# A change to a kernel

A Trainium2 kernel in Tile for eight cores. Each change is traced through the code before it is run; then its result is given, and at the end why.

## The inputs

From the reference program:

~~~python
D_MODEL = 1024
BATCH = 1
SEQ = 512
DEPTH = 1
DEC_BATCH = 1
DEC_SEQ = 1024
PAST_LEN = 128
HEAD_DIM = 64
HEADS_PER_GROUP = 8
ATTN_PATTERNS = ((128, 1), (512, 4), (2048, 16))
N_GROUPS = len(ATTN_PATTERNS)
N_ATTN_HEADS = N_GROUPS * HEADS_PER_GROUP
ATTN_WIDTH = N_ATTN_HEADS * HEAD_DIM
ATTN_OUT = HEADS_PER_GROUP * HEAD_DIM
SGU_WIDTH = D_MODEL
CHUNK = 128
SGU_GROUPS = 8
SGU_GROUP_DIM = SGU_WIDTH // SGU_GROUPS
D_FF = 4 * D_MODEL
IN_COLS = 3 * ATTN_WIDTH + 2 * SGU_WIDTH + 2 * D_MODEL
EPS = 1e-6
MASK_VALUE = -1e30
kernel_name = "gated_dilated_attn_sgu_encoder"
_drawn_inputs = setup_float32
def setup_float32(seed: int = 0) -> dict:
    key = jax.random.key(0)
    ks = jax.random.split(key, 16)
    f32 = jnp.float32
    def normal(k, shape, scale):
        return jax.random.normal(k, shape, f32) * scale
    return {
        "x_prompt": normal(ks[0], (BATCH, SEQ, D_MODEL), 1.0),
        "x_sample": normal(ks[1], (DEC_BATCH, DEC_SEQ, D_MODEL), 1.0),
        "g_mix": 1.0 + normal(ks[2], (DEPTH, D_MODEL), 0.02),
        "w_in": normal(ks[3], (DEPTH, D_MODEL, IN_COLS), D_MODEL ** -0.5),
        "w_s": normal(ks[4], (DEPTH, SGU_GROUPS, CHUNK, CHUNK), CHUNK ** -0.5),
        "b_s": 1.0 + normal(ks[5], (DEPTH, SGU_GROUPS, CHUNK), 0.02),
        "g_sgu": 1.0 + normal(ks[6], (DEPTH, SGU_WIDTH), 0.02),
        "w_branch_a": normal(ks[7], (DEPTH, ATTN_OUT, D_MODEL), ATTN_OUT ** -0.5),
        "w_branch_b": normal(ks[8], (DEPTH, SGU_WIDTH, D_MODEL), SGU_WIDTH ** -0.5),
        "w_out": normal(ks[9], (DEPTH, D_MODEL, D_MODEL), D_MODEL ** -0.5),
        "g_mlp": 1.0 + normal(ks[10], (DEPTH, D_MODEL), 0.02),
        "w_up": normal(ks[11], (DEPTH, D_MODEL, D_FF), D_MODEL ** -0.5),
        "w_down": normal(ks[12], (DEPTH, D_FF, D_MODEL), D_FF ** -0.5),
        "g_final": 1.0 + normal(ks[13], (D_MODEL,), 0.02),
    }
def setup_float32(seed=0):
    import zlib
    import numpy as np
    out = dict(_drawn_inputs(seed))
    spreads = {}
    factors = {'g_mix': 4.095, 'b_s': 29.71, 'g_sgu': 29.545, 'g_mlp': 15.338, 'g_final': 7.541}
    for name, (base, spread) in spreads.items():
        noise = np.random.default_rng([zlib.crc32(name.encode()), seed]).standard_normal(out[name].shape)
        drawn = base * np.exp(spread * noise) if base else spread * noise
        out[name] = __import__('jax').numpy.asarray(drawn.astype(out[name].dtype))
    for name, factor in factors.items():
        out[name] = (out[name] * factor).astype(out[name].dtype)
    return out
def setup_inputs():
    return {k: jnp.asarray(v).astype(jnp.bfloat16) for k, v in setup_float32(0).items()}
~~~

## The kernel

This version passes the check below. Parts that the changes do not touch are left out, as marked.

~~~python
import numpy as np
import ml_dtypes
import concourse.bass as bass
import concourse.tile as tile
from concourse import mybir
from concourse.dve_ops import TENSOR_TENSOR_REDUCE, TENSOR_TENSOR_REDUCE_ADD_MIN
from concourse.kernels.custom_comms.mesh import (
    tile_mesh_allgather_device,
    tile_mesh_alltoall_device,
)
BF = mybir.dt.bfloat16
F32 = mybir.dt.float32
# ... lines 13 to 15 left out
EPS = 1e-6
NEG = -1e30
ALL = ("core_a", "core_b", "hbm")
GRP = [list(range(8))]
AW = 1536
def input_shard_spec():
    return {
        "w_s": (None, ALL, None, None),
        "b_s": (None, ALL, None),
        "g_sgu": (None, ALL),
    }
def _tables():
    i = np.arange(128)[:, None]
    c = np.arange(256)[None, :]
    rel = np.abs(c - 64 - i)
    t256 = np.where(rel <= 64, -rel, NEG)
    q = np.arange(128)[None, :]
    d = np.abs(i - q)
    bnd = np.where(((i < 64) != (q < 64)) & (d <= 64), -d, NEG)
    g2s = np.where(i // 64 == q // 64, -d, NEG)
    g2p = np.where(i // 32 == q // 32, -d, NEG)
# ... lines 37 to 52 stand in the diff
    RB = RA + 40 * KB
    RC = RB + 53 * KB
    with tc.sbuf_pool(name="big", bufs=1) as pool, tc.psum_pool(name="ps", bufs=1) as psum:
        cur = {"r0": R0, "ra": RA, "rb": RB, "rc": RC}
        lim = {"r0": RA, "ra": RB, "rb": RC, "rc": RC + 65 * KB}
        def T(region, name, shape, dtype=BF):
            n = int(np.prod(shape[1:])) * mybir.dt.size(dtype)
            n = (n + 31) // 32 * 32
            off = cur[region]
            cur[region] += n
            assert cur[region] <= lim[region], (region, name, cur[region] - lim[region])
            return pool.tile(shape, dtype, name=name, tag=name, offset=off)
        def PS(tag, shape, dtype=F32):
# ... lines 66 to 152 stand in the diff
            s.va12 = T("rc", "va12" + name, [128, nb, 2, 128])
            s.va1b = T("rc", "va1b" + name, [128, 4, 128]) if nb == 8 else None
            s.uT = T("rc", "uT" + name, [128, n])
            s.vs = T("rc", "vs" + name, [128, nb, 128])
            s.ss = T("rc", "ss" + name, [128, nb], F32)
            s.ssg = T("r0", "ssg" + name, [128, 8, nb], F32)
            s.sg = T("rc", "sg" + name, [128, 8, 2, tok])
            s.su = T("rc", "su" + name, [128, 8, tok])
            s.sa = T("rc", "sa" + name, [64, 8, tok])
# ... lines 162 to 176 stand in the diff
        pT = [T("rc", f"pT{i}", [128, 512]) for i in range(3)]
        gt = [pf[0]]
# ... lines 179 to 206 stand in the diff
            if g == 0:
                return t[0:64, 512 * c : 512 * c + 512], None
            d = 4 if g == 1 else 16
# ... lines 210 to 216 stand in the diff
                    nc.tensor.matmul(ps[:], wt[:, k, col : col + 128], rhs(k), start=k == 0, stop=k == 7)
                return ps
            def evac(dst, g, src, eng, scale):
                out, d = order(s, g, dst, c)
                if d is not None:
                    src = src.rearrange("p (j r) -> p j r", r=d)
                if eng == "act":
                    nc.scalar.activation(out, src, ACT.Copy, scale=scale)
                else:
                    nc.vector.tensor_scalar(out, src, scale, None, ALU.mult)
            ps = mm(0)
            evac(s.q[0], 0, ps[0:64, :], "act", 0.125)
            evac(s.q[1], 1, ps[64:128, :], "dve", 0.125)
            ps = mm(128)
            evac(s.q[2], 2, ps[0:64, :], "act", 0.125)
            evac(s.k[0], 0, ps[64:128, :], "dve", 1.0)
            ps = mm(256)
            evac(s.k[1], 1, ps[0:64, :], "act", 1.0)
            evac(s.k[2], 2, ps[64:128, :], "dve", 1.0)
            ps = mm(384)
            w = 128
            nc.scalar.activation(
                res(s.vT[0:64, :], 4)[:, 128 * c : 128 * c + 128, :],
                ps[0:64, :].rearrange("p (j r) -> p j r", r=4), ACT.Copy)
            nc.vector.tensor_copy(
                res(s.vT[64:128, :], 16)[:, 32 * c : 32 * c + 32, :],
                ps[64:128, :].rearrange("p (j r) -> p j r", r=16))
# ... lines 244 to 267 stand in the diff
                nc.vector.custom_op(
                    TENSOR_TENSOR_REDUCE, out=junk[:, 0:128], in0=s.vs[:, b + j, :], in1=s.vs[:, b + j, :],
                    s0=0.0, s1=1.0, accum_out=s.ss[:, b + j : b + j + 1])
        def v_rest(s):
            nb = s.nb
            nc.vector.tensor_copy(s.va0b[0:64, :, 0:64], s.va0[64:128, 0 : nb - 1, 0:64])
            nc.vector.tensor_copy(s.va0b[64:128, :, 0:64], s.va0[0:64, 1:nb, 0:64])
            for i0 in range(0, nb, 4):
                ps = PS("at", [128, 4, 2, 64], BF)
                for i in range(4):
                    nc.tensor.transpose(ps[:, i, :, :].rearrange("p a b -> p (a b)"), s.vT[:, 128 * (i0 + i) : 128 * (i0 + i) + 128], ident[:])
                nc.vector.tensor_copy(s.va12[:, i0 : i0 + 4, :, 0:64], ps[:])
            if nb == 8:
                v = s.va12[:].rearrange("p (r h) g e -> p r h g e", h=2)
                nc.vector.tensor_copy(s.va1b[0:64, :, 0:64], v[64:128, :, 0, 0, 0:64])
                nc.vector.tensor_copy(s.va1b[64:128, :, 0:64], v[0:64, :, 1, 0, 0:64])
        def s1(s):
            nb, n = s.nb, s.n
            s.nm = T("r0", "nm" + s.name, [128, 3 * nb], F32)
            s.nmb = T("r0", "nmb" + s.name, [128, 3 * nb])
            jobs = []
            for b in range(nb):
                lo, hi = max(0, 128 * b - 64), min(n, 128 * b + 192)
                jobs.append((0, b, lo, hi, bias0[:, lo - 128 * b + 64 : hi - 128 * b + 64], b))
            for i in range(nb):
                if nb == 8:
                    r, h = i // 2, i % 2
                    lo, hi = (0, 192) if h == 0 else (64, 256)
                    off = lo - 128 * h + 64
                    jobs.append((1, i, 256 * r + lo, 256 * r + hi, bias1[:, off : off + 192], nb + i))
                else:
                    jobs.append((1, i, 128 * i, 128 * i + 128, bias1[:, 64:192], nb + i))
            for i in range(nb):
                jobs.append((2, i, 128 * i, 128 * i + 128, s.bias2[:], 2 * nb + i))
# ... lines 302 to 308 stand in the diff
                        s0=3e38, s1=-1.0, accum_out=s.nm[:, col : col + 1])
            nc.vector.tensor_copy(s.nmb[:], s.nm[:])
        def outcols(s, g, i, half):
            if g == 0:
                return [(i // 4, lambda a, i=i: a[:, 128 * (i % 4) : 128 * (i % 4) + 128], lambda p: p)]
            if g == 1:
                r, c = (i // 2, i % 2) if s.nb == 8 else (i, 0)
                return [(c, lambda a, r=r: a.rearrange("p (j r) -> p r j", r=4)[:, r, :], lambda p: p)]
            rn = 2 if s.nb == 8 else 4
            out = []
            for c in range(s.nch):
# ... lines 320 to 325 left out
        def rows(s):
            nb = s.nb
            for c in range(s.nch):
                R = []
                for g in range(3):
                    ps = PS("at", [128, 512])
                    for i in range(nb):
                        for cc, fo, fi in outcols(s, g, i, 0):
                            if cc == c:
                                col = g * nb + i
                                nc.tensor.matmul(fo(ps[:]), s.nmb[:, col : col + 1].to_broadcast([128, 128]), fi(ident[:]), start=True, stop=True)
                    R.append(ps)
                nc.scalar.activation(mrow[64:65, :], R[0][64:65, :], ACT.Copy)
                nc.vector.tensor_tensor(mrow[64:65, :], mrow[64:65, :], R[1][64:65, :], ALU.min)
                q0 = s.q[0][64:65, 512 * c : 512 * c + 512]
# ... lines 341 to 349 stand in the diff
            m0 = [(0, i, 128 * i, 128 * i, s.va0[:, i, :], outcols(s, 0, i, 0)) for i in range(nb)]
            b0 = []
            for i in range(nb - 1):
                lo = 128 * i + 64
                if i % 4 == 3:
                    oc = [(0, lambda a: a[:, 448:512], lambda p: p[:, 0:64]), (1, lambda a: a[:, 0:64], lambda p: p[:, 64:128])]
                else:
                    oc = [(i // 4, lambda a, o=128 * (i % 4) + 64: a[:, o : o + 128], lambda p: p)]
                b0.append((0, i, lo, lo, s.va0b[:, i, :], oc))
            m1 = [(1, i, 128 * i, 128 * i, s.va12[:, i, 0, :], outcols(s, 1, i, 0)) for i in range(nb)]
            b1 = []
            if nb == 8:
                for r in range(4):
                    lo = 256 * r + 64
# ... lines 364 to 367 left out
                    b1.append((1, r, lo, lo, s.va1b[:, r, :], oc))
            m2 = [(2, i, 128 * i, 128 * i, s.va12[:, i, 1, :], outcols(s, 2, i, 0)) for i in range(nb)]
            for lst, tb in ((m0, bias0[:, 64:192]), (b0, bnd0[:]), (m1, bias1[:, 64:192]), (b1, bnd1[:]), (m2, s.bias2[:])):
                for a in range(0, len(lst), 4):
                    groups.append((lst[a : a + 4], tb))
            acc = [PS("acc", [128, 512]) for _ in range(s.nch)]
            total = [0] * s.nch
            for lst, _ in groups:
                for t in lst:
                    for c, _, _ in t[5]:
                        total[c] += 1
            seen = [0] * s.nch
            for gi, (lst, tb) in enumerate(groups):
                m = len(lst)
                ps = PS("at", [128, 4, 128])
                for j, (g, i, ko, qo, va, oc) in enumerate(lst):
                    nc.tensor.matmul(ps[:, j, :], s.k[g][:, ko : ko + 128], s.q[g][:, qo : qo + 128], start=True, stop=True)
                f = pf[gi % 2]
                p = pT[gi % 3]
                nc.vector.tensor_tensor(
                    f[:, 0 : 128 * m].rearrange("p (a b) -> p a b", a=m), ps[:, 0:m, :],
                    tb.unsqueeze(1).to_broadcast([128, m, 128]), ALU.add)
                nc.scalar.activation(p[:, 0 : 128 * m], f[:, 0 : 128 * m], ACT.Exp)
                for j, (g, i, ko, qo, va, oc) in enumerate(lst):
                    pt = p[:, 128 * j : 128 * j + 128]
# ... lines 393 to 405 stand in the diff
            tile_mesh_alltoall_device(tc, dst, src, replica_groups=GRP)
        def sgu(s):
            tile_mesh_allgather_device(tc, s.ssg[:], s.ss[:], "R p f -> S p R f", replica_groups=GRP)
            rv = T("r0", "rv" + s.name, [128, s.nb], F32)
            nc.vector.tensor_reduce(rv[:], s.ssg[:].rearrange("p r n -> p n r"), AX.X, ALU.add)
            nc.gpsimd.tensor_scalar(rv[:], rv[:], 1.0 / 1024, EPS, ALU.mult, ALU.add)
            nc.gpsimd.tensor_tensor(rv[:], rv[:], mhalf[:, 0 : s.nb], ALU.pow)
            for b in range(s.nb):
                nc.vector.tensor_scalar(s.vs[:, b, :], s.vs[:, b, :], rv[:, b : b + 1], None, ALU.mult)
            for c in range(s.nch):
                ps = PS("mm", [128, 4, 128])
                for j in range(4):
                    nc.tensor.matmul(ps[:, j, :], s.vs[:, 4 * c + j, :], wsT[:], start=True, stop=True)
# ... lines 419 to 486 stand in the diff
        WD = (0, 6, 13, 20, 32)
        wd = []
        def load_wd(region, i):
            wd.append(T(region, f"wd{i}", [128, WD[i + 1] - WD[i], 1024]))
            nc.sync.dma_start(out=wd[i][:], in_=wk("w_down", 8)[:, WD[i] : WD[i + 1], :])
# ... lines 492 to 509 stand in the diff
                    c = c0 + j
                    for k in range(8):
                        nc.tensor.matmul(pb[:, j, :], wb[:, k, 128 * c : 128 * c + 128], s.ru[:, k, :], start=k == 0, stop=k == 7)
                nc.vector.tensor_tensor(t1[:].rearrange("p (a b) -> p a b", a=per), pb[:], s.rg[:, c0 : c0 + per, 1, :], ALU.mult)
                pa = PS("mm", [128, per, t])
                for j in range(per):
                    c = c0 + j
                    for k in range(4):
                        nc.tensor.matmul(pa[:, j, :], wa[:, k, 128 * c : 128 * c + 128], s.at[:, k, :], start=k == 0, stop=k == 3)
                nc.vector.tensor_tensor(t2[:].rearrange("p (a b) -> p a b", a=per), pa[:], s.rg[:, c0 : c0 + per, 0, :], ALU.mult)
                nc.vector.tensor_tensor(s.mg[:, c0 : c0 + per, :].rearrange("p a b -> p (a b)"), t1[:], t2[:], ALU.add)
# ... lines 521 to 531 stand in the diff
                    c = c0 + j
                    for k in range(8):
                        nc.tensor.matmul(po[:, j, :], wo[:, k, 128 * c : 128 * c + 128], s.mg[:, k, :], start=k == 0, stop=k == 7)
                nc.vector.tensor_tensor(s.x1[:, c0 : c0 + per, :], po[:], s.xT[:, c0 : c0 + per, :], ALU.add)
                nc.scalar.activation(sq[:, c0 : c0 + per, :], s.x1[:, c0 : c0 + per, :], ACT.Square)
            nc.vector.tensor_tensor(xg[:], s.x1[:], gT[:, 8:16].unsqueeze(2).to_broadcast([128, 8, t]), ALU.mult)
            pr = PS("mm", [128, t])
            for k in range(8):
                nc.tensor.matmul(pr[:], ones[:], sq[:, k, :], start=k == 0, stop=k == 7)
            rb = T("r0", "rb" + s.name, [128, t], F32)
            nc.scalar.activation(rb[:], pr[:], ACT.Ln, scale=1.0 / 1024, bias=epsb[:])
            nc.scalar.activation(rb[:], rb[:], ACT.Exp, scale=-0.5)
            nc.vector.tensor_tensor(s.h2[:], xg[:], rb[:].unsqueeze(1).to_broadcast([128, 8, t]), ALU.mult)
# ... lines 545 to 553 stand in the diff
                for j in range(per):
                    f = f0 + j
                    w = wu[f // 12 > 0]
                    fc = 128 * (f - (12 if f >= 12 else 0))
                    for k in range(8):
                        nc.tensor.matmul(pu[:, j, :], w[:, k, fc : fc + 128], s.h2[:, k, :], start=k == 0, stop=k == 7)
                rl = relu[n % 2]
                nc.scalar.activation(rl[:], pu[:].rearrange("p a b -> p (a b)"), ACT.Relu)
# ... lines 562 to 571 stand in the diff
                    for f in range(32):
                        nc.tensor.matmul(pd[:, j, :], wdt(f)[:, 128 * c : 128 * c + 128], s.r2[:, f, :], start=f == 0, stop=f == 31)
                xs_ = s.x1[:, c0 : c0 + per, :]
                nc.vector.tensor_tensor(xs_, pd[:], xs_, ALU.add)
                nc.scalar.activation(s.sq[:, c0 : c0 + per, :], xs_, ACT.Square)
# ... lines 577 to 605 stand in the diff
        outproj(P)
        cur["ra"] = RA
        load_wd("ra", 3)
        yrS = T("ra", "yrS", [128, 8, 1024])
        up(S)
        down(S, outs[1], yrS)
        up(P)
        cur["rb"] = RB
# ... lines 614 to 617 stand in the diff
~~~

## The check

Each version is built for the chip and then run in the instruction-level simulator with its race detector on. The run must end, and the outputs must be finite and agree with the reference within bounds. A version can fail by a data race, a semaphore race, a deadlock, NaN or inf, wrong values, a read of memory that it has not written, or a refusal by the build. The simulator fills memory that was never written with NaN and refuses most reads of bytes that still belong to an earlier tile. Tile gives a tile its slot at its first write; tiles of one tag take their slots in the order in which the code first writes them, while other ready work may be reordered; a deadlock over slots is found when the kernel is built.

## Change 1, to the kernel above

~~~diff
--- before.py
+++ after.py
@@ -37,16 +37,18 @@
     tab = np.concatenate([t256, bnd, g2s, g2p], axis=1).astype(ml_dtypes.bfloat16)
     sl = (2.0 ** (-8.0 * np.arange(1, 25) / 24)).astype(np.float32).reshape(3, 8)
     sl = sl * np.array([1, 4, 16], np.float32)[:, None]
-    slopes = np.ascontiguousarray(np.broadcast_to(sl.T[:, None, :], (8, 128, 3))).astype(np.float32)
+    first = (np.arange(8) < 4).astype(np.float32)
+    cols = np.concatenate([sl.T, first[:, None], 1 - first[:, None]], axis=1)
+    slopes = np.ascontiguousarray(np.broadcast_to(cols[:, None, :], (8, 128, 5))).astype(np.float32)
     return tab, slopes, np.eye(128, dtype=ml_dtypes.bfloat16)
 class Seq:
     pass
 def kernel(tc, ins, outs):
     nc = tc.nc
-    pid = nc.sync.partition_id()
     tab_np, slopes_np, eye_np = _tables()
     tab_d = nc.inline_tensor(tab_np, name="own_tab")
     slopes_d = nc.inline_tensor(slopes_np, name="own_slopes")
+    ones_d = nc.inline_tensor(np.ones((1, 3072), ml_dtypes.bfloat16), name="own_ones")
     eye_d = nc.inline_tensor(eye_np, name="own_eye")
     KB = 1024
     R0, RA = 0, 49 * KB
@@ -66,87 +68,115 @@
             bufs = {"mm": 3, "at": 3, "acc": 2}[tag]
             return psum.tile(shape, dtype, name="ps_" + tag, tag=tag, bufs=bufs)
         ident = T("r0", "ident", [128, 128])
+        gmn = T("r0", "gmn", [8, 128])
         nc.scalar.dma_start(out=ident[:], in_=eye_d[:, :])
+        nc.scalar.dma_start(out=gmn[:], in_=ins["g_mix"][0, :].rearrange("(k p) -> k p", p=128))
         x_s, x_p = ins["x_sample"], ins["x_prompt"]
-        xb = [T("rb", f"xb{i}", [128, 1024]) for i in range(4)]
-        xs = [T("rb", f"xs{i}", [128, 1024]) for i in range(2)]
+        wa = T("ra", "wa", [128, 4, 1024])
+        wb = T("ra", "wb", [128, 8, 1024])
+        ra_wo = cur["ra"]
+        xb = [T("ra", f"xb{i}", [128, 1024]) for i in range(4)]
+        xs = [T("ra", f"xs{i}", [128, 1024]) for i in range(2)]
+        xown = T("ra", "xown", [128, 1024])
+        xoth = T("ra", "xoth", [128, 1024])
+        xr = T("rb", "xr", [128, 1024])
+        xrp = T("rb", "xrp", [64, 1024])
         wt = T("rb", "wt", [128, 8, 1088])
-        hTS = T("rb", "hTS", [128, 8, 1024])
-        hTP = T("rb", "hTP", [128, 8, 512])
+        hT0 = T("rb", "hT0", [128, 8, 512])
+        hTo = T("rb", "hTo", [128, 8, 128])
+        hTg = T("rb", "hTg", [128, 8, 8, 128])
         w_in = ins["w_in"]
         wsrc = w_in[0, :, :].rearrange("(k p) c -> p k c", p=128)
+        for b in range(4):
+            nc.sync.dma_start(out=xb[b][:], in_=x_s[0, 128 * b : 128 * b + 128, :])
+        pid = nc.sync.partition_id()
         def load_w(dst0, width, src0):
             nc.sync.dma_start(
                 out=wt[:, :, dst0 : dst0 + width],
                 in_=wsrc[:, :, bass.ds(pid * width + src0, width)],
                 allow_slow_non_contiguous=True,
             )
-        def load_x(src, b, n):
-            nc.sync.dma_start(out=xb[n % 4][:], in_=src[0, 128 * b : 128 * b + 128, :])
-        gains = T("r0", "gains", [128, 128])
-        nc.gpsimd.memset(gains[:], 0.0)
-        for n, key in enumerate(("g_mix", "g_mlp")):
-            nc.scalar.dma_start(out=gains[8 * n : 8 * n + 8, :], in_=ins[key][0, :].rearrange("(k p) -> k p", p=128))
-        nc.scalar.dma_start(out=gains[16:24, :], in_=ins["g_final"][:].rearrange("(k p) -> k p", p=128))
-        nc.scalar.dma_start(out=gains[24:25, :], in_=ins["g_sgu"][0:1, :])
-        wsn = T("r0", "wsn", [128, 128])
-        nc.scalar.dma_start(out=wsn[:], in_=ins["w_s"][0, 0, :, :])
-        bsb = T("r0", "bsb", [128, 128])
-        nc.scalar.dma_start(out=bsb[:], in_=ins["b_s"][0, 0, :].partition_broadcast(128))
-        slopes = T("r0", "slopes", [128, 3], F32)
+        pid4 = pid % 4
+        load_w(0, 64, 0)
+        load_w(64, 64, 512)
+        slopes = T("r0", "slopes", [128, 5], F32)
         nc.sync.dma_start(out=slopes[:], in_=slopes_d[bass.ds(pid, 1), :, :].rearrange("o p g -> (o p) g"))
-        tabb = T("rc", "tabb", [128, 640])
-        nc.scalar.dma_start(out=tabb[:], in_=tab_d[:, :])
-        for b in range(4):
-            load_x(x_s, b, b)
-        for g in range(3):
-            load_w(64 * g, 64, 512 * g)
+        nc.sync.dma_start(out=xown[:], in_=x_s[0, bass.ds(pid4 * 128 + 512, 128), :])
+        nc.sync.dma_start(out=xoth[:], in_=x_p[0, bass.ds(pid4 * 128, 128), :])
+        load_w(128, 64, 1024)
         for g in range(3):
             load_w(192 + 64 * g, 64, AW + 512 * g)
         for g in (1, 2):
             load_w(384 + 64 * (g - 1), 64, 2 * AW + 512 * g)
         load_w(896, 64, 2 * AW)
+        load_w(960, 128, 3 * AW + 1024)
         load_w(512, 128, 3 * AW)
-        load_w(960, 128, 3 * AW + 1024)
         load_w(640, 128, 3 * AW + 2048)
         load_w(768, 128, 3 * AW + 3072)
+        tabb = T("rc", "tabb", [128, 640])
+        nc.sync.dma_start(out=tabb[:], in_=tab_d[:, :])
+        kt = {}
+        for nm, n in (("S", 1024), ("P", 512)):
+            kt[nm] = T("rc", "kt" + nm, [65, 3, n])
+            nc.sync.dma_start(out=kt[nm][64:65, :, :].rearrange("p g n -> p (g n)"), in_=ones_d[:, 0 : 3 * n])
+        for h in range(2):
+            nc.sync.dma_start(out=xr[64 * h : 64 * h + 64, :], in_=x_s[0, bass.ds(pid * 64 + 512 * h, 64), :])
+        nc.sync.dma_start(out=xrp[:], in_=x_p[0, bass.ds(pid * 64, 64), :])
+        gains = T("r0", "gains", [128, 128])
+        nc.gpsimd.memset(gains[:], 0.0)
+        nc.sync.dma_start(out=gains[0:8, :], in_=ins["g_mlp"][0, :].rearrange("(k p) -> k p", p=128))
+        nc.sync.dma_start(out=gains[8:16, :], in_=ins["g_final"][:].rearrange("(k p) -> k p", p=128))
+        nc.sync.dma_start(out=gains[16:17, :], in_=ins["g_sgu"][0:1, :])
+        wsn = T("r0", "wsn", [128, 128])
+        nc.sync.dma_start(out=wsn[:], in_=ins["w_s"][0, 0, :, :])
+        bsb = T("r0", "bsb", [128, 128])
+        nc.sync.dma_start(out=bsb[:], in_=ins["b_s"][0, 0, :].partition_broadcast(128))
+        wu = [T("r0", "wu0", [128, 8, 1536])]
+        wk = lambda key, k: ins[key][0, :, :].rearrange("(k p) c -> p k c", p=128)
+        nc.sync.dma_start(out=wa[:], in_=wk("w_branch_a", 4))
+        nc.sync.dma_start(out=wb[:], in_=wk("w_branch_b", 8))
+        nc.sync.dma_start(out=wu[0][:], in_=wk("w_up", 8)[:, :, 0:1536])
+        mhalf = T("r0", "mhalf", [128, 12], F32)
+        nc.gpsimd.memset(mhalf[:], -0.5)
         ones = T("r0", "ones", [128, 128])
         nc.gpsimd.memset(ones[:], 1.0)
         epsb = T("r0", "epsb", [128, 1], F32)
         nc.gpsimd.memset(epsb[:], EPS)
-        mhalf = T("r0", "mhalf", [128, 12], F32)
-        nc.gpsimd.memset(mhalf[:], -0.5)
+        tc.keep_in_program_order(nc.scalar.preload_act_table_set("gelu_and_others"))
         gT = T("r0", "gT", [128, 25], F32)
         ps = PS("at", [128, 1024], BF)
-        nc.tensor.transpose(ps[:, 0:128], gains[:], ident[:])
-        nc.vector.tensor_copy(gT[:], ps[:, 0:25])
+        nc.tensor.transpose(ps[:, 0:8], gmn[:], ident[0:8, 0:8])
+        nc.vector.tensor_copy(gT[:, 0:8], ps[:, 0:8])
         wsT = T("r0", "wsT", [128, 128])
-        ps = PS("at", [128, 1024], BF)
-        nc.tensor.transpose(ps[:, 0:128], wsn[:], ident[:])
-        nc.vector.tensor_copy(wsT[:], ps[:, 0:128])
         bias0 = T("r0", "bias0", [128, 256], F32)
         bias1 = T("r0", "bias1", [128, 256], F32)
         bnd0 = T("r0", "bnd0", [128, 128], F32)
         bnd1 = T("r0", "bnd1", [128, 128], F32)
         bias2s = T("r0", "bias2s", [128, 128], F32)
         bias2p = T("r0", "bias2p", [128, 128], F32)
-        for dst, src, g in (
-            (bias0, tabb[:, 0:256], 0),
-            (bias1, tabb[:, 0:256], 1),
-            (bnd0, tabb[:, 256:384], 0),
-            (bnd1, tabb[:, 256:384], 1),
-            (bias2s, tabb[:, 384:512], 2),
-            (bias2p, tabb[:, 512:640], 2),
-        ):
-            nc.gpsimd.tensor_scalar(dst[:], src, slopes[:, g : g + 1], None, ALU.mult)
-        def seq(name, n, hT, tok, bias2):
+        def consts():
+            ps = PS("at", [128, 1024], BF)
+            nc.tensor.transpose(ps[:, 0:128], gains[:], ident[:])
+            nc.tensor.transpose(ps[:, 128:256], wsn[:], ident[:])
+            nc.vector.tensor_copy(gT[:, 8:25], ps[:, 0:17])
+            nc.vector.tensor_copy(wsT[:], ps[:, 128:256])
+            for dst, src, g in (
+                (bias0, tabb[:, 0:256], 0),
+                (bias1, tabb[:, 0:256], 1),
+                (bnd0, tabb[:, 256:384], 0),
+                (bnd1, tabb[:, 256:384], 1),
+                (bias2s, tabb[:, 384:512], 2),
+                (bias2p, tabb[:, 512:640], 2),
+            ):
+                nc.vector.tensor_scalar(dst[:], src, slopes[:, g : g + 1], None, ALU.mult)
+        def seq(name, n, tok, bias2):
             s = Seq()
-            s.name, s.n, s.nb, s.hT, s.tok, s.bias2 = name, n, n // 128, hT, tok, bias2
+            s.name, s.n, s.nb, s.tok, s.bias2 = name, n, n // 128, tok, bias2
             nb = s.nb
             s.nch = n // 512
             s.x1, s.x0 = None, None
             s.q = [T("rc", f"q{g}{name}", [65, n]) for g in range(3)]
-            s.k = [T("rc", f"k{g}{name}", [65, n]) for g in range(3)]
+            s.k = [kt[name][:, g, :] for g in range(3)]
             s.vT = T("rc", "vT" + name, [128, n])
             s.va0 = T("rc", "va0" + name, [128, nb, 128])
             s.va0b = T("rc", "va0b" + name, [128, nb - 1, 128])
@@ -162,15 +192,18 @@
             s.rg = T("r0", "rg" + name, [128, 8, 2, tok])
             s.ru = T("r0", "ru" + name, [128, 8, tok])
             s.ra = T("r0", "ra" + name, [64, 8, tok])
-            s.xT = T("r0", "xT" + name, [128, 8, tok])
-            for g in range(3):
-                nc.gpsimd.memset(s.q[g][64:65, :], 0.0)
-                nc.gpsimd.memset(s.k[g][64:65, :], 1.0)
             for va in (s.va0[:], s.va0b[:], s.va12[:]) + ((s.va1b[:],) if nb == 8 else ()):
-                nc.gpsimd.memset(va, 1.0)
+                nc.gpsimd.memset(va[..., 64:128], 1.0)
             return s
-        S = seq("S", 1024, hTS, 128, bias2s)
-        P = seq("P", 512, hTP, 64, bias2p)
+        S = seq("S", 1024, 128, bias2s)
+        rc_s = cur["rc"]
+        P = seq("P", 512, 64, bias2p)
+        xTa = T("r0", "xTa", [128, 8, 192])
+        S.xT, P.xT = xTa[:, :, 0:128], xTa[:, :, 128:192]
+        S.rhs = lambda k, c: hT0[:, k, :] if c == 0 else hTg[:, 0:4, k, :]
+        P.rhs = lambda k, c: hTg[:, 4:8, k, :]
+        S.lhs = lambda k, b: hT0[:, k, 128 * b : 128 * b + 128] if b < 4 else hTg[:, b - 4, k, :]
+        P.lhs = lambda k, b: hTg[:, b + 4, k, :]
         rwork = cur["rc"]
         junk = T("rc", "junk", [128, 256])
         pf = [T("rc", f"pf{i}", [128, 512], F32) for i in range(2)]
@@ -179,28 +212,23 @@
         sgt = [T("rc", f"sgt{i}", [128, 512]) for i in range(1)]
         mrow = T("rc", "mrow", [65, 512], F32)
         st = [T("r0", f"st{i}", [128, 4], F32) for i in range(4)]
-        def prep(s, src, b0, nb, first):
-            acc = st[(first * 2) % 4]
-            for j in range(nb):
-                xt = xb[(first + j) % 4]
-                nc.scalar.activation(xs[(first + j) % 2][:], xt[:], ACT.Square, accum_out=acc[:, j : j + 1])
-            r = st[(first * 2 + 1) % 4]
-            nc.gpsimd.tensor_scalar(r[:, 0:nb], acc[:, 0:nb], 1.0 / 1024, EPS, ALU.mult, ALU.add)
-            nc.gpsimd.tensor_tensor(r[:, 0:nb], r[:, 0:nb], mhalf[:, 0:nb], ALU.pow)
-            for j in range(nb):
-                xt = xb[(first + j) % 4]
-                sc = xs[(first + j) % 2]
-                nc.vector.tensor_scalar(sc[:], xt[:], r[:, j : j + 1], None, ALU.mult)
-                ps = PS("at", [128, 8, 128], BF)
+        def prep(n, xt, dst):
+            acc, r = st[n % 4][:, 0:1], st[n % 4][:, 1:2]
+            sc = xs[n % 2]
+            nc.scalar.activation(sc[:], xt[:], ACT.Square, accum_out=acc)
+            nc.gpsimd.tensor_scalar(r, acc, 1.0 / 1024, EPS, ALU.mult, ALU.add)
+            nc.gpsimd.tensor_tensor(r, r, mhalf[:, 0:1], ALU.pow)
+            nc.vector.tensor_scalar(sc[:], xt[:], r, None, ALU.mult)
+            ps = PS("at", [128, 8, 128], BF)
+            for k in range(8):
+                nc.tensor.transpose(ps[:, k, :], sc[:, 128 * k : 128 * k + 128], ident[:])
+            nc.vector.tensor_tensor(dst, ps[:], gT[:, 0:8].unsqueeze(2).to_broadcast([128, 8, 128]), ALU.mult)
+        def residual():
+            for src, n, o in ((xr, 128, 0), (xrp, 64, 128)):
+                ps = PS("at", [128, 8, n], BF)
                 for k in range(8):
-                    nc.tensor.transpose(ps[:, k, :], sc[:, 128 * k : 128 * k + 128], ident[:])
-                b = b0 + j
-                nc.vector.tensor_tensor(
-                    s.hT[:, :, 128 * b : 128 * b + 128],
-                    ps[:],
-                    gT[:, 0:8].unsqueeze(2).to_broadcast([128, 8, 128]),
-                    ALU.mult,
-                )
+                    nc.tensor.transpose(ps[:, k, :], src[:, 128 * k : 128 * k + 128], ident[0:n, 0:n])
+                nc.vector.tensor_copy(xTa[:, :, o : o + n], ps[:])
         def res(ap, d):
             return ap.rearrange("p (r j) -> p j r", r=d)
         def order(s, g, t, c):
@@ -210,7 +238,7 @@
             w = 512 // d
             return res(t[0:64, :], d)[:, w * c : w * c + w, :], d
         def proj_T(s, c):
-            rhs = lambda k: s.hT[:, k, 512 * c : 512 * c + 512]
+            rhs = lambda k: s.rhs(k, c)
             def mm(col):
                 ps = PS("mm", [128, 512])
                 for k in range(8):
@@ -244,24 +272,23 @@
         def proj_u(s, c):
             ps = PS("mm", [128, 512])
             for k in range(8):
-                nc.tensor.matmul(ps[:], wt[:, k, 512:640], s.hT[:, k, 512 * c : 512 * c + 512], start=k == 0, stop=k == 7)
+                nc.tensor.matmul(ps[:], wt[:, k, 512:640], s.rhs(k, c), start=k == 0, stop=k == 7)
             nc.scalar.activation(s.uT[:, 512 * c : 512 * c + 512], ps[:], ACT.Gelu)
         def proj_gates(s, c):
-            m = 512 // s.tok
             for gi in range(2):
                 ps = PS("mm", [128, 512])
                 for k in range(8):
                     col = 640 + 128 * gi
-                    nc.tensor.matmul(ps[:], wt[:, k, col : col + 128], s.hT[:, k, 512 * c : 512 * c + 512], start=k == 0, stop=k == 7)
+                    nc.tensor.matmul(ps[:], wt[:, k, col : col + 128], s.rhs(k, c), start=k == 0, stop=k == 7)
                 nc.scalar.activation(gt[0][:], ps[:], ACT.Tanh, scale=0.5)
                 nc.vector.tensor_scalar(
-                    s.sg[:, m * c : m * c + m, gi, :],
-                    gt[0][:].rearrange("p (s t) -> p s t", s=m), 0.5, 0.5, ALU.mult, ALU.add)
+                    s.sg[:, :, gi, 64 * c : 64 * c + 64],
+                    gt[0][:].rearrange("p (s t) -> p s t", s=8), 0.5, 0.5, ALU.mult, ALU.add)
         def proj_nat(s, b):
             ps = PS("mm", [128, 2, 192])
             for j in range(2):
                 for k in range(8):
-                    nc.tensor.matmul(ps[:, j, :], s.hT[:, k, 128 * (b + j) : 128 * (b + j) + 128], wt[:, k, 896:1088], start=k == 0, stop=k == 7)
+                    nc.tensor.matmul(ps[:, j, :], s.lhs(k, b + j), wt[:, k, 896:1088], start=k == 0, stop=k == 7)
             nc.vector.tensor_copy(s.va0[:, b : b + 2, 0:64], ps[:, :, 0:64])
             nc.scalar.activation(s.vs[:, b : b + 2, :], ps[:, :, 64:192], ACT.Gelu)
             for j in range(2):
@@ -302,7 +329,7 @@
             for a in range(0, len(jobs), 2):
                 ps = PS("at", [128, 2, 256])
                 for j, (g, i, lo, hi, tb, col) in enumerate(jobs[a : a + 2]):
-                    nc.tensor.matmul(ps[:, j, 0 : hi - lo], s.q[g][:, 128 * i : 128 * i + 128], s.k[g][:, lo:hi], start=True, stop=True)
+                    nc.tensor.matmul(ps[:, j, 0 : hi - lo], s.q[g][0:64, 128 * i : 128 * i + 128], s.k[g][0:64, lo:hi], start=True, stop=True)
                 for j, (g, i, lo, hi, tb, col) in enumerate(jobs[a : a + 2]):
                     nc.vector.custom_op(
                         TENSOR_TENSOR_REDUCE_ADD_MIN, out=junk[:, 0 : hi - lo], in0=ps[:, j, 0 : hi - lo], in1=tb,
@@ -341,9 +368,12 @@
                 nc.vector.tensor_tensor(q0, mrow[64:65, :], R[2][64:65, :], ALU.min)
                 for g, d in ((1, 4), (2, 16)):
                     w = 512 // d
-                    nc.gpsimd.tensor_copy(
-                        res(s.q[g][64:65, :], d)[:, w * c : w * c + w, :],
-                        q0.rearrange("p (j r) -> p j r", r=d))
+                    dst = res(s.q[g][64:65, :], d)[:, w * c : w * c + w, :]
+                    src = q0.rearrange("p (j r) -> p j r", r=d)
+                    if g == 1:
+                        nc.vector.tensor_copy(dst, src)
+                    else:
+                        nc.scalar.activation(dst, src, ACT.Copy)
         def s2(s):
             nb, n = s.nb, s.n
             groups = []
@@ -393,13 +423,13 @@
                     for c, fo, fi in oc:
                         nc.tensor.matmul(fo(acc[c][:]), va, fi(pt), start=seen[c] == 0, stop=seen[c] == total[c] - 1, skip_group_check=True)
                         seen[c] += 1
-            m = 512 // s.tok
             for c in range(s.nch):
                 rl = pf[c % 2]
                 nc.scalar.activation(rl[0:64, :], acc[c][64:128, :], ACT.Ln)
                 nc.scalar.activation(rl[0:64, :], rl[0:64, :], ACT.Exp, scale=-1.0)
                 nc.vector.tensor_tensor(
-                    s.sa[:, m * c : m * c + m, :].rearrange("p a b -> p (a b)"), acc[c][0:64, :], rl[0:64, :], ALU.mult)
+                    s.sa[:, :, 64 * c : 64 * c + 64], acc[c][0:64, :].rearrange("p (a b) -> p a b", a=8),
+                    rl[0:64, :].rearrange("p (a b) -> p a b", a=8), ALU.mult)
         def flat(t):
             return t[:].rearrange("p s g t -> p s (g t)")
         def a2a(dst, src):
@@ -419,68 +449,52 @@
                 nc.vector.scalar_tensor_tensor(
                     sgt[0][:].rearrange("p (a b) -> p a b", a=4), ps[:], gT[:, 24:25],
                     bsb[:].unsqueeze(1).to_broadcast([128, 4, 128]), ALU.mult, ALU.add)
-                m = 512 // s.tok
                 nc.vector.tensor_tensor(
-                    s.su[:, m * c : m * c + m, :].rearrange("p a b -> p (a b)"), sgt[0][:], s.uT[:, 512 * c : 512 * c + 512], ALU.mult)
+                    s.su[:, :, 64 * c : 64 * c + 64], sgt[0][:].rearrange("p (a b) -> p a b", a=8),
+                    s.uT[:, 512 * c : 512 * c + 512].rearrange("p (a b) -> p a b", a=8), ALU.mult)
             a2a(s.ru[:], s.su[:])
-        def own_x(s, src):
-            xo = xb[0 if s.nb == 8 else 1][0 : s.tok, :]
-            nc.sync.dma_start(out=xo, in_=src[0, bass.ds(pid * s.tok, s.tok), :])
-            ps = PS("at", [128, 8, s.tok], BF)
-            for k in range(8):
-                nc.tensor.transpose(ps[:, k, :], xo[:, 128 * k : 128 * k + 128], ident[0 : s.tok, 0 : s.tok])
-            nc.vector.tensor_copy(s.xT[:], ps[:])
-        prep(S, x_s, 0, 2, 0)
-        prep(S, x_s, 2, 2, 2)
-        load_x(x_s, 4, 4)
-        load_x(x_s, 5, 5)
-        load_x(x_s, 6, 6)
-        load_x(x_s, 7, 7)
+        for b in range(4):
+            prep(b, xb[b], hT0[:, :, 128 * b : 128 * b + 128])
+        nc.scalar.activation(xown[:], xown[:], ACT.Copy, scale=slopes[:, 3:4])
+        nc.vector.scalar_tensor_tensor(xown[:], xoth[:], slopes[:, 4:5], xown[:], ALU.mult, ALU.add)
+        prep(4, xown, hTo[:])
+        tile_mesh_allgather_device(
+            tc, hTg[:].rearrange("p r k t -> p r (k t)"), hTo[:].rearrange("p k t -> p (k t)"), "R p f -> S p R f", replica_groups=GRP)
         proj_T(S, 0)
         proj_nat(S, 0)
         proj_nat(S, 2)
-        proj_u(S, 0)
-        proj_gates(S, 0)
-        prep(S, x_s, 4, 2, 4)
-        prep(S, x_s, 6, 2, 6)
-        for b in range(4):
-            load_x(x_p, b, 8 + b)
+        consts()
         proj_T(S, 1)
+        s1(S)
         proj_nat(S, 4)
         proj_nat(S, 6)
+        v_rest(S)
+        proj_u(S, 0)
         proj_u(S, 1)
+        proj_gates(S, 0)
         proj_gates(S, 1)
-        wa = T("ra", "wa", [128, 4, 1024])
-        wb = T("ra", "wb", [128, 8, 1024])
+        residual()
+        cur["ra"] = ra_wo
         wo = T("ra", "wo", [128, 8, 1024])
-        wu = [T("r0", "wu0", [128, 8, 1536])]
-        wk = lambda key, k: ins[key][0, :, :].rearrange("(k p) c -> p k c", p=128)
-        nc.sync.dma_start(out=wa[:], in_=wk("w_branch_a", 4))
-        nc.sync.dma_start(out=wb[:], in_=wk("w_branch_b", 8))
         nc.sync.dma_start(out=wo[:], in_=wk("w_out", 8))
-        nc.sync.dma_start(out=wu[0][:], in_=wk("w_up", 8)[:, :, 0:1536])
+        rows(S)
+        tc.keep_in_program_order(nc.scalar.preload_act_table_set("natural_log_exp_and_others"))
+        s2(S)
+        a2a(S.ra[:], S.sa[:])
         a2a(flat(S.rg), flat(S.sg))
-        v_rest(S)
-        s1(S)
-        rows(S)
-        s2(S)
+        proj_T(P, 0)
         sgu(S)
-        a2a(S.ra[:], S.sa[:])
-        prep(P, x_p, 0, 4, 8)
-        proj_T(P, 0)
         proj_nat(P, 0)
         proj_nat(P, 2)
         proj_u(P, 0)
         proj_gates(P, 0)
-        a2a(flat(P.rg), flat(P.sg))
         v_rest(P)
         s1(P)
         rows(P)
         s2(P)
+        a2a(P.ra[:], P.sa[:])
+        a2a(flat(P.rg), flat(P.sg))
         sgu(P)
-        a2a(P.ra[:], P.sa[:])
-        own_x(S, x_s)
-        own_x(P, x_p)
         cur["rb"] = RB
         wu.append(T("rb", "wu1", [128, 8, 2560]))
         nc.sync.dma_start(out=wu[1][:], in_=wk("w_up", 8)[:, :, 1536:4096])
@@ -492,18 +506,30 @@
         def wdt(f):
             i = max(j for j in range(4) if WD[j] <= f)
             return wd[i][:, f - WD[i], :]
+        cur["rc"] = RC
+        t1 = T("rc", "t1", [128, 512])
+        t2 = T("rc", "t2", [128, 512])
+        relu = [T("rc", f"relu{i}", [128, 512]) for i in range(2)]
+        for s in (S, P):
+            t = s.tok
+            s.at = T("rc", "at" + s.name, [128, 4, t])
+            s.mg = T("rc", "mg" + s.name, [128, 8, t])
+            s.x1 = T("rc", "x1" + s.name, [128, 8, t], F32)
+            s.sq = T("rc", "sq" + s.name, [128, 8, t])
+            s.xg = T("rc", "xg" + s.name, [128, 8, t])
+            s.h2 = T("rc", "h2" + s.name, [128, 8, t])
+        S.r2 = T("rc", "r2", [128, 32, 128])[:]
+        ysS = T("rc", "ysS", [128, 1024])
+        assert cur["rc"] <= rc_s, (cur["rc"], rc_s)
         load_wd("rb", 0)
-        cur["rc"] = RC
         load_wd("rc", 1)
         load_wd("rc", 2)
         def branch(s):
             t = s.tok
             per = 512 // t
-            s.at = T("rc", "at" + s.name, [128, 4, t])
             ra = s.ra[:].rearrange("p (a two) f -> p a two f", two=2)
             nc.vector.tensor_copy(s.at[0:64, :, :], ra[:, :, 0, :])
             nc.vector.tensor_copy(s.at[64:128, :, :], ra[:, :, 1, :])
-            s.mg = T("rc", "mg" + s.name, [128, 8, t])
             for c0 in range(0, 8, per):
                 pb = PS("mm", [128, per, t])
                 for j in range(per):
@@ -521,11 +547,7 @@
         def outproj(s):
             t = s.tok
             per = 512 // t
-            s.x1 = T("rc", "x1" + s.name, [128, 8, t], F32)
-            sq = T("rc", "sq" + s.name, [128, 8, t])
-            s.sq = sq
-            xg = T("rc", "xg" + s.name, [128, 8, t])
-            s.h2 = T("rc", "h2" + s.name, [128, 8, t])
+            sq, xg = s.sq, s.xg
             for c0 in range(0, 8, per):
                 po = PS("mm", [128, per, t])
                 for j in range(per):
@@ -545,9 +567,7 @@
         def up(s):
             t = s.tok
             per = 512 // t
-            if t == 128:
-                s.r2 = T("rc", "r2", [128, 32, t])[:]
-            else:
+            if t == 64:
                 s.r2 = S.r2[:, 0:16, :].rearrange("p a (b t) -> p (a b) t", t=t)
             for n, f0 in enumerate(range(0, 32, per)):
                 pu = PS("mm", [128, per, t])
@@ -562,10 +582,10 @@
                 nc.vector.tensor_tensor(s.r2[:, f0 : f0 + per, :].rearrange("p a b -> p (a b)"), rl[:], rl[:], ALU.mult)
         def down(s, out, yr):
             t = s.tok
-            per = 512 // t
             pss = PS("acc", [t, 1])
             x2g = s.mg
-            for c0 in range(0, 8, per):
+            for c0, c1 in ((0, 4), (4, 8)) if t == 128 else ((0, 4), (4, 7), (7, 8)):
+                per = c1 - c0
                 pd = PS("mm", [128, per, t])
                 for j in range(per):
                     c = c0 + j
@@ -577,29 +597,28 @@
                 nc.vector.tensor_tensor(x2g[:, c0 : c0 + per, :], xs_, gT[:, 16 + c0 : 16 + c0 + per].unsqueeze(2).to_broadcast([128, per, t]), ALU.mult)
             for k in range(8):
                 nc.tensor.matmul(pss[:], s.sq[:, k, :], ones[:, 0:1], start=k == 0, stop=k == 7)
-            py = PS("at", [t, 8, 128], BF)
+            py = [PS("at", [t, 4, 128], BF) for _ in range(2)]
             for k in range(8):
-                nc.tensor.transpose(py[:, k, :], x2g[:, k, :], ident[:])
+                nc.tensor.transpose(py[k // 4][:, k % 4, :], x2g[:, k, :], ident[:])
             ry = T("r0", "ry" + s.name, [t, 1], F32)
             nc.vector.tensor_scalar(ry[:], pss[:], 1.0 / 1024, EPS, ALU.mult, ALU.add)
             nc.gpsimd.tensor_tensor(ry[:], ry[:], mhalf[0:t, 0:1], ALU.pow)
             if t == 128:
-                ys = T("rc", "ys" + s.name, [128, 1024])
-                nc.vector.tensor_scalar(ys[:, 0:512], py[:, 0:4, :].rearrange("p a b -> p (a b)"), ry[:], None, ALU.mult)
-                nc.scalar.activation(ys[:, 512:1024], py[:, 4:8, :].rearrange("p a b -> p (a b)"), ACT.Copy, scale=ry[:])
+                ys = ysS
+                nc.vector.tensor_scalar(ys[:, 0:512], py[0][:].rearrange("p a b -> p (a b)"), ry[:], None, ALU.mult)
+                nc.scalar.activation(ys[:, 512:1024], py[1][:].rearrange("p a b -> p (a b)"), ACT.Copy, scale=ry[:])
                 tile_mesh_allgather_device(tc, yr[:], ys[:], "R p f -> S p R f", replica_groups=GRP)
-                nc.sync.dma_start(out=out[0, :, :].rearrange("(r p) d -> p r d", p=128), in_=yr[:])
+                for h in range(2):
+                    nc.sync.dma_start(
+                        out=out[0, 512 * h : 512 * h + 512, :].rearrange("(r p) d -> p r d", p=64), in_=yr[64 * h : 64 * h + 64, :, :])
             else:
                 ys = t1
-                nc.vector.tensor_scalar(ys[0:64, :], py[:, 0:4, :].rearrange("p a b -> p (a b)"), ry[:], None, ALU.mult)
-                nc.scalar.activation(ys[64:128, :], py[:, 4:8, :].rearrange("p a b -> p (a b)"), ACT.Copy, scale=ry[:])
+                nc.vector.tensor_scalar(ys[0:64, :], py[0][:].rearrange("p a b -> p (a b)"), ry[:], None, ALU.mult)
+                nc.scalar.activation(ys[64:128, :], py[1][:].rearrange("p a b -> p (a b)"), ACT.Copy, scale=ry[:])
                 tile_mesh_allgather_device(tc, yr[:], ys[:], "R p f -> S p R f", replica_groups=GRP)
                 for h in range(2):
                     nc.sync.dma_start(
                         out=out[0, :, 512 * h : 512 * h + 512].rearrange("(r p) d -> p r d", p=64), in_=yr[64 * h : 64 * h + 64, :, :])
-        t1 = T("rc", "t1", [128, 512])
-        t2 = T("rc", "t2", [128, 512])
-        relu = [T("rc", f"relu{i}", [128, 512]) for i in range(2)]
         branch(S)
         outproj(S)
         branch(P)
@@ -614,4 +633,4 @@
         yrP = T("rb", "yrP", [128, 8, 512])
         down(P, outs[0], yrP)
         import sys
-        print({k: (cur[k] , lim[k]) for k in cur}, file=sys.stderr)
+        print({k: (cur[k] , lim[k]) for k in cur}, rc_s, file=sys.stderr)
~~~

### Trace

1. Hunks in order.
 - `_tables`: slopes become 5 columns (slope×3, rank<4, rank≥4); `own_ones` [1, 3072] is new.
 - Loads: `xb`, `xs`, `xown`, `xoth` move to region ra beside `wa`, `wb`; `xr`, `xrp`, `hT0`, `hTo`, `hTg` sit in rb; `kt` in rc holds K with a ones row; `gmn` splits from `gains`.
 - `consts()` defers biases, `wsT` and gT[:, 8:25].
 - `seq`: the row-64 memsets go; the va memset covers columns 64:128; `xTa` is shared.
 - `prep` handles one block; `residual` replaces `own_x`; `rhs`/`lhs` choose a buffer.
 - `sg`, `sa`, `su` are laid out in 64-token pieces.
 - `s1` uses K=64; `rows` copies on Vector and Scalar.
 - Late tiles move to the rc head under `assert cur["rc"] <= rc_s`; `down` has new chunks, two `py` tiles and new output rows; order and table preloads change.

2. Region ra: wa 8192 + wb 16384 = 24576 bytes; four xb 8192, two xs 4096, xown 2048, xoth 2048 reach 40960. The limit is 40·1024 = 40960 and the assert is `<=`, so it fits exactly. `cur["ra"] = ra_wo` puts `wo` (16384) over 24576..40960. Its DMA is traced after `prep(4, ...)`, the last reader of xb, xs, xown and xoth, so Tile orders it behind them. Later wd3 24576 + yrS 16384 = 40960 also fits.

3. Region r0, limit 50176. The constants: ident, gmn, gains, wsn, bsb 256 each, slopes 32: 1312. wu0 24576: 25888. mhalf 64, ones 256, epsb 32, gT 128, wsT 256: 26624. Biases 4096: 30720. S's ssg/rg/ru/ra 8448 and P's 4224: 43392. xTa 3072 and st 128: 46592. nm/nmb 256, rv 64, rb 768, ry 64: 47744. This fits, with 2432 to spare.

4. Region rc, limit 66560. tabb 1280, ktS 6144, ktP 3072: 10496. S adds 29472 (q 6144, vT 2048, va0 2048, va0b 1792, va12 4096, va1b 1024, uT 2048, vs 2048, ss 32, sg 4096, su 2048, sa 2048), so rc_s = 39968. P adds 14112 and the work tiles 10752: 64832, inside. After the reset: t1, t2, relu 4096; S 13312; P 6656; r2 8192; ysS 2048: 34304, below rc_s. wd1 and wd2 at 14336 each end at 62976. Region rb: 2+2+17+8+2+16 = 47 KiB of 53, then wu1 40 + wd0 12 = 52. All the overlays are first written by code traced after `sgu(P)`, the last work on the old tiles.

5. Is row 64 of q read before it is written, now that the memset is gone? `s1` slices `s.q[g][0:64, ...]` and `s.k[g][0:64, lo:hi]`, so it never touches it. `s2` reads all 65 rows, after `rows(s)`. There, q0 for c=0 and c=1 covers columns 0:512 and 512:1024 of q[0]; for g=1, w=128 and `[:, 128*c : 128*c+128, :]` over four residues covers 1024; for g=2, w=32 over 16 covers it too. P has one chunk: 128·4 = 512 and 32·16 = 512. K's row comes from the DMA `ones_d[:, 0 : 3 * n]`, 3072 and 1536 elements for 3·1024 and 3·512. The question closes with every byte written.

6. va columns 0:64: va0 from `proj_nat`, va0b, va12 and va1b from `v_rest`, both partition halves each, traced before `s2`. The 64:128 half is memset to 1.0, which the denominator uses. No NaN source remains here.

7. Block exchange. Rank 2: `first`=1, xown = x_s rows 768..895, S block 6. Rank 5: pid4=1, xoth = x_p rows 128..255, P block 1, kept by column 4. `xown*first` then `xoth*(1-first)+xown` is exact with factors 0 and 1. The gather gives hTg[:, r] = rank r's block. `S.lhs(k, 6)` reads hTg[:, 2]; `P.lhs(k, 1)` reads hTg[:, 5]; the rhs slices 0:4 and 4:8 agree. The dynamic end is 3·128+512+128 = 1024, in bounds. hTg lies on rb bytes that no earlier tile owned.

8. Matmul operand shape: out `ps[:]` is [128, 512], moving `hTg[:, 0:4, k, :]` is [128, 4, 128], 512 elements with step 1024 per block. The Trainium skill allows 512 moving columns and takes partitions from dim 0 alone, which holds here. The printed lines do not show whether the builder wants equal shapes rather than equal counts. Likewise `va[..., 64:128]` needs ellipsis indexing on an access pattern. Both remain small build risks.

9. Token ownership. Column 512c+64s+t goes to rank s, token 64c+t in `sg`, `sa` and `su`. `xr` loads x_s rows pid·64+512h onto partitions 64h, so xTa[:, :, 0:128] matches; xrp gives 128:192. The output writes yr[64h..] to rows 512h+64r+p. For s=3, c=1, t=5 the source is token 709; the output gives 512+192+5 = 709. Consistent.

10. Gains: gmn transposed through ident[0:8, 0:8] gives [128, 8] to gT 0:8. gains rows 0:8 g_mlp, 8:16 g_final, 16 g_sgu give ps[:, 0:17] to gT[:, 8:25]; readers use 8:16, 16+c0 and 24. `consts()` precedes `s1` and `sgu`. Biases move to Vector, both inputs in SBUF, so that operand pair is legal.

11. PSUM: mm 3, at 3, acc 2 fill eight banks. Two `py` tiles fit three at slots, and `rows` holds three with nothing else needed to release them. Each py half is read by one engine only, so ScalarE and VectorE read different banks. `down` for t=64 runs c 0..3, 4..6, 7: all eight once. `pd` with per 3 is 768 bytes, within one bank.

12. `prep(4)` reuses st[0] and xs[0]; those are held tiles, with accesses tracked by Tile. `rows` copies q0 through Vector and Scalar, both starting at partition 64, from SBUF to SBUF. Collectives are traced in one order on every core: hTg, S.ra, S.rg, ssg and ru, then P's, and last the output gathers into yrS and yrP. No crossed wait appears. The table preloads only choose which set is loaded and when.

13. No step yields a fault. The riskiest new access is the read of hTg by `S.rhs`/`P.rhs`; the gather into `hTg[:].rearrange(...)`, traced before `proj_T(S, 0)`, closes it. What remains is builder acceptance in step 8. The forecast is a pass.

Verdict before the run: it passes the check (chance of passing: 77 in 100).

### Result

The version passed the check.

## Why change 1 passed

A near version read memory that it had not written, or went out of bounds:

~~~text
concourse.bass_interp.WorkerFailure: Worker process crashed during simulation: 1 (exit code 1), 2 (exit code 1), 3 (exit code 1), 4 (exit code 1), 5 (exit code 1), 6 (exit code 1), 7 (exit code 1), 8 (exit code 1)
Worker 1 raised RuntimeError: Attempt to read data for sbuf tensor va0S_187 (id: 47) accessed memory that's partially uninitialized
(The other workers' errors are in this exception's `raised`, and on stderr.)
~~~

From that version to this one:

~~~diff
--- before.py
+++ after.py
@@ -466,8 +466,8 @@
         consts()
         proj_T(S, 1)
-        v_rest(S)
         s1(S)
         proj_nat(S, 4)
         proj_nat(S, 6)
+        v_rest(S)
         proj_u(S, 0)
         proj_u(S, 1)
~~~

The place most easily broken is `v_rest(S)`. It copies every block of S in one go: `s.va0[64:128, 0 : nb - 1, 0:64]` and `s.va0[0:64, 1:nb, 0:64]`, with nb = 8, so blocks 0 to 7. Columns 0:64 of `va0` come only from `proj_nat`, two blocks per call, since the change narrows the memset to `va[..., 64:128]`. The printed order is `proj_nat(S, 0)`, `proj_nat(S, 2)`, `consts()`, `proj_T(S, 1)`, `s1(S)`, `proj_nat(S, 4)`, `proj_nat(S, 6)`, `v_rest(S)`, so all eight blocks are written first.

The near version had `v_rest(S)` straight after `proj_T(S, 1)`. Blocks 4 to 7 were then unwritten in columns 0:64, and the message names that tile: "sbuf tensor va0S_187 ... partially uninitialized". The deciding rule is from the code and the message: Tile orders a read behind writes already traced, so a producer called later in the code cannot supply it. Under the former memset over all of `va` those bytes would have held 1.0, so an early call would likely have given wrong values instead (not run).

The other dropped fill, row 64 of `s.q`, is safe because `s1` slices `[0:64, ...]` and `rows(s)` writes the row before `s2`.

On a chip. No chip run of this version is shown, and a pass in the simulator leaves that open.

The trace in hindsight. The forecast was right. Step 6 decides it: `va0` from `proj_nat`, the other three from `v_rest`, all before `s2`. It does not spell out that `v_rest(S)` itself reads `va0` and needs all four `proj_nat` calls first, the one order the near version broke. Step 4's "Region rb: 2+2+17+8+2+16 = 47 KiB" recounts correctly. Step 12 lists the order "hTg, S.ra, S.rg, ssg and ru, then P's", which agrees with the calls before `down`. Step 4's "All the overlays" holds for regions rc and rb only: the DMA into `wo` in ra is traced before `rows(S)`, and step 2 covers it. The pass settles step 8's doubts: the build took the [128, 4, 128] moving operand against a [128, 512] output, and `va[..., 64:128]`. Step 12's remark on table preloads was a guess about a call whose body is not printed.

To carry over. When a change narrows a fill of a tile and moves its producers, check that every whole-tile reader is called after the last partial producer, block by block.
